# A change to a kernel

A Trainium2 kernel in raw Bass for eight cores. Each change is traced through the code before it is run; then its result is given, and at the end why.

## The inputs

From the reference program:

~~~python
D_MODEL = 1024
BATCH = 1
SEQ = 16384
DEPTH = 1
DEC_BATCH = 128
DEC_SEQ = 8
PAST_LEN = 16384
ATTN_WIDTH = D_MODEL // 2
POOL_WIDTH = D_MODEL - ATTN_WIDTH
HEAD_DIM = 64
N_HEADS = ATTN_WIDTH // HEAD_DIM
N_KV_HEADS = 2
GROUP = N_HEADS // N_KV_HEADS
WINDOW = 128
BLOCK = 128
ROPE_THETA = 10000.0
POOL_WINDOWS = (2, 4, 8, 16)
N_POOL_GROUPS = len(POOL_WINDOWS)
POOL_CG = POOL_WIDTH // N_POOL_GROUPS
POOL_BUF = max(POOL_WINDOWS) - 1
D_FF = 4 * D_MODEL
PLE_DIM = 256
EPS = 1e-6
Q_COLS = N_HEADS * HEAD_DIM
KV_COLS = N_KV_HEADS * HEAD_DIM
IN_COLS = Q_COLS + 2 * KV_COLS + POOL_WIDTH
NEG = -1e30
def setup_inputs(seed: int = 0) -> dict:
    key = jax.random.key(seed)
    ks = jax.random.split(key, 24)
    f32 = jnp.float32
    nrm = lambda k, s: jax.random.normal(k, s, f32)
    gain = lambda k, n: 1.0 + 0.1 * nrm(k, (DEPTH, n))
    return {
        "x_prompt": nrm(ks[0], (BATCH, SEQ, D_MODEL)),
        "x_sample": nrm(ks[1], (DEC_BATCH, DEC_SEQ, D_MODEL)),
        "state_k": nrm(ks[2], (DEPTH, DEC_BATCH, WINDOW, N_KV_HEADS, HEAD_DIM)),
        "state_v": nrm(ks[3], (DEPTH, DEC_BATCH, WINDOW, N_KV_HEADS, HEAD_DIM)),
        "state_pool": nrm(ks[4], (DEPTH, DEC_BATCH, POOL_BUF, POOL_WIDTH)),
        "p_prompt": nrm(ks[5], (DEPTH, BATCH, SEQ, PLE_DIM)),
        "p_sample": nrm(ks[6], (DEPTH, DEC_BATCH, DEC_SEQ, PLE_DIM)),
        "w_in": nrm(ks[7], (DEPTH, D_MODEL, IN_COLS)) * D_MODEL ** -0.5,
        "attn_sinks": 0.5 * nrm(ks[8], (DEPTH, N_HEADS)),
        "pool_w": nrm(ks[9], (DEPTH, N_POOL_GROUPS, POOL_CG, POOL_CG)) * POOL_CG ** -0.5,
        "pool_scale": gain(ks[10], POOL_WIDTH),
        "g_attn_out": gain(ks[11], ATTN_WIDTH),
        "g_pool_out": gain(ks[12], POOL_WIDTH),
        "w_out": nrm(ks[13], (DEPTH, ATTN_WIDTH + POOL_WIDTH, D_MODEL)) * (ATTN_WIDTH + POOL_WIDTH) ** -0.5,
        "g_pre_mix": gain(ks[14], D_MODEL),
        "g_post_mix": gain(ks[15], D_MODEL),
        "g_pre_mlp": gain(ks[16], D_MODEL),
        "g_post_mlp": gain(ks[17], D_MODEL),
        "w_up": nrm(ks[18], (DEPTH, D_MODEL, D_FF)) * D_MODEL ** -0.5,
        "w_down": nrm(ks[19], (DEPTH, D_FF, D_MODEL)) * D_FF ** -0.5,
        "w_ple": nrm(ks[20], (DEPTH, PLE_DIM, D_MODEL)) * PLE_DIM ** -0.5,
        "w_ple_gate": nrm(ks[21], (DEPTH, D_MODEL, D_MODEL)) * D_MODEL ** -0.5,
        "b_ple_gate": 0.01 * nrm(ks[22], (DEPTH, D_MODEL)),
    }
~~~

## The kernel

This version passes the check below. Parts that the changes do not touch are left out, as marked.

~~~python
import math
import numpy as np
import concourse.bass as bass
import concourse.mybir as mybir
from concourse.bass_utils import run_bass_kernel_spmd
F32 = mybir.dt.float32
BF16 = mybir.dt.bfloat16
I32 = mybir.dt.int32
AF = mybir.ActivationFunctionType
ALU = mybir.AluOpType
NCORES = 8
D = 1024
# ... lines 13 to 17 left out
GT = [[0, 1, 17], [2, 3, 4], [5, 6, 7], [8, 9, 10], [11, 12, 13], [14, 15, 16]]
NG = len(GT)
RT = [[t for t in g if t != HALO] for g in GT]
PT_ = [[t for t in g if t not in (HALO, SAMP)] for g in GT]
NC = [128 * len(g) for g in GT]
NR = [128 * len(g) for g in RT]
# ... lines 24 to 27 left out
EOFF = [2 * sum(NR[:g]) for g in range(NG)]
W = 384
UBANK = [5, 6, 3, 4]
# ... lines 31 to 36 stand in the diff
    else:
        out = [(g - 1, GT[g - 1].index(PT_[g - 1][-1]), ("next",))]
# ... lines 39 to 44 left out
def first_part(a, t, f, P, ahead):
    n, nt = len(steps(a)), len(RT[a])
    o = [(P["tab"] if a else TIME["tab0"], ("tab", a, 0)), (P["xm"], ("xm", a, 0)), (P["xm"] + 1, ("xr", a, 0)),
         (P["m2"], ("m2", a, 0)), (P["m2"] + 1, ("mr", a, 0)), (P["m5"], ("m5", a, 0)), (P["m5"] + 1, ("hr", a, 0)),
         (P["v"], ("v", a, 0)), (P["ve"], ("ve", a, 0)), (P["cmP"], ("cmP", a, 0)), (P["cmP"] + 1, ("cpr", a, 0)),
         (P["cmA"], ("cmA", a, 0)), (P["cmA"] + 1, ("car", a, 0))]
    for j, (kind, i) in enumerate((("q", 0), ("q", 1), ("k", 0))):
        o += [(P["q"] + P["q_step"] * j, (kind, a, i)), (P["qr"] + P["q_step"] * j, (kind + "r", a, i))]
    for c in range(8):
        o += [(P["xs"] + P["xs_step"] * c, ("xs", a, c)), (P["h"] + 0.65 * c, ("h", a, c)),
              (P["out"] + P["out_step"] * c, ("out", a, c)), (P["oe"] + P["out_step"] * c, ("oe", a, c)),
              (P["m3"] + P["m3_step"] * c, ("m3", a, c)), (P["m4"] + P["m3_step"] * c, ("m4", a, c)),
              (P["m6"] + 0.65 * c, ("m6", a, c))]
    for c in range(4):
        o += [(P["u"] + P["u_step"] * c, ("u", a, c)), (P["ue"] + P["u_step"] * c, ("ue", a, c)),
              (P["pool"] + P["pool_step"] * c, ("pool", a, c)), (P["pmm"] + P["pmm_step"] * c, ("pmm", a, c)),
              (P["pe"] + P["pmm_step"] * c, ("pe", a, c)), (P["ctP"] + 0.6 * c, ("ct", a, 4 + c)),
              (P["ctA"] + 0.6 * c, ("ct", a, c))]
    for j in range(2 * n):
        q = P["qk"] + P["qk_step"] * j
        o += [(q, ("qk", a, j)), (q + P["ex"], ("ex", a, j)), (q + P["mk"], ("mk", a, j))]
    for i in range(nt):
# ... lines 67 to 72 stand in the diff
        o += [(up + ustep * m, ("up", g, m)), (up + ustep * m + 1.7, ("re", g, m)), (dn + dstep * m / 4, ("down", g, m))]
    for c in range(8):
        o += [(dn + dstep * (c + 1) + 0.4, ("fe", g, c)), (x3 + 1.1 * c, ("x3", g, c)), (x3 + 1.8 + 1.1 * c, ("xb", g, c)),
              (gt + gstep * c, ("gate", g, c)), (gt + gstep * c + 1.7, ("tn", g, c))]
    return o
PACE = {
    "tab": 16.0, "xs": 0.0, "xs_step": 0.88, "xm": 9.5, "h": 11.5, "q": 20.0, "q_step": 3.44, "qr": 18.6, "u": 28.0,
    "u_step": 1.26, "ue": 20.0, "pool": 33.0, "pool_step": 3.72, "v": 29.5, "ve": 30.0, "qk": 37.5, "qk_step": 1.86,
    "ex": 0.0, "mk": 0.0, "pmm": 40.0, "pmm_step": 1.85, "pe": 40.8, "pv": 47.0, "pd": 45.7, "pl": 49.7, "pn": 47.0,
    "ps": 53.0, "pa": 52.5, "pv_step": 5.62, "cmP": 58.5, "ctP": 57.8, "cmA": 68.0, "ctA": 72.3, "out": 72.0,
    "out_step": 1.46, "oe": 78.1, "m2": 93.5, "m3": 94.0, "m3_step": 1.81, "m4": 100.6, "m5": 117.5, "m6": 142.5,
}
PACE0 = {
    "tab": 0.0, "xs": 0.0, "xs_step": 0.85, "xm": 7.5, "h": 8.5, "q": 13.5, "q_step": 4.6, "qr": 15.6, "u": 23.5,
    "u_step": 2.26, "ue": 24.0, "pool": 31.5, "pool_step": 2.05, "v": 35.0, "ve": 37.5, "qk": 36.5, "qk_step": 2.14,
    "ex": 0.7, "mk": 3.0, "pmm": 42.0, "pmm_step": 1.4, "pe": 42.8, "pv": 49.0, "pd": 49.7, "pl": 51.2, "pn": 52.0,
    "ps": 55.0, "pa": 57.0, "pv_step": 3.85, "cmP": 50.5, "ctP": 53.3, "cmA": 67.5, "ctA": 66.8, "out": 70.5,
# ... lines 90 to 100 stand in the diff
    T = TIME
# ... lines 102 to 115 stand in the diff
def pieces(kind):
    return [(g, i) for k, g, i in ORDER if k == kind]
class Signal:
    def __init__(self, nc, ctx, name, events, by=1):
        cm = nc.semaphore("s_" + name)
        self.sem = cm.__enter__()
        ctx.append(cm)
        self.at = {ev: (i + 1) * by for i, ev in enumerate(events)}
        assert len(self.at) == len(events)
        self.last = len(events) * by
def build_nc():
    nc = bass.Bass("TRN2", target_bir_lowering=False)
    def din(name, shape):
        return nc.dram_tensor(name, list(shape), F32, kind="ExternalInput").ap()
    def dout(name, shape):
        return nc.dram_tensor(name, list(shape), F32, kind="ExternalOutput").ap()
    def dscr(name, shape):
        return nc.dram_tensor(name, list(shape), BF16, kind="Internal").ap()
# ... lines 134 to 162 left out
    uout_s = dout("uout_s", [128, 4 * 16 * 23])
    scr = {"out": dscr("scr_out", [2, 128, 4096]), "up": dscr("scr_up", [8, 128, 4096]),
# ... lines 165 to 172 stand in the diff
    sem_ctx = []
    def signal(name, events, by=1):
        return Signal(nc, sem_ctx, name, events, by)
    psc = nc.psum_tensor("ps", [128, 8, 512], F32)
    ps = psc.__enter__()
    arena = nc.sbuf_tensor("arena", [128, 212800], mybir.dt.uint8)
    arena.__enter__()
    BASE = 16512
    top = [BASE]
    def at(name, shape, dt, offset=None):
        size = 4 if dt in (F32, I32) else 2
        for s in shape[1:]:
            size *= s
        size = (size + 31) // 32 * 32
        if offset is None:
            offset = top[0]
            top[0] += size
            assert top[0] <= 16512 + 212800, (name, top[0])
        return nc.alloc_sbuf_tensor_at(name, list(shape), dt, offset=offset)
    xbuf = [at("xbuf%d" % i, [128, 8 * W], F32) for i in range(NX)]
    rot = [at("rot%d" % i, [128, 8 * W], BF16) for i in range(NX)]
    o_ff = top[0]
    ff = at("ff", [128, 8 * W], F32)
    o_h1 = top[0]
    h1T = at("h1T", [128, 32, W], BF16)
    ksT = at("ksT", [128, 2, 16, 128], BF16, o_h1)
    vsT = at("vsT", [128, 16, 128], BF16, o_h1 + 8192)
# ... lines 200 to 205 stand in the diff
    sA_w = at("pwf", [128, 512], F32, o_pt)[:]
    sB_w = at("psf", [128, 512], F32, o_pt + 2048)[:]
    o_rt = top[0]
# ... lines 209 to 224 left out
    sq = [at("sq%d" % i, [128, W], F32) for i in range(3)]
    accX = at("accX", [128, W], F32)
    accP = at("accP", [128, W], F32)
    accB = at("accB", [128, W], F32)
# ... lines 229 to 231 left out
    RX = at("RX", [128, W], F32)
    RA = at("RA", [128, W], F32)
    o_rp = top[0]
# ... lines 235 to 242 stand in the diff
    wp = at("wp", [128, 2, D], BF16)
    pw = at("pw", [128, 512], BF16)
    ring = [at("ring%d" % i, [128, 4096], BF16) for i in range(NRING)]
# ... lines 246 to 250 left out
    gcol = at("gcol", [128, 48], F32)
    bh = at("bh", [128, 8], F32)
    esk = at("esk", [128, 4], F32)
# ... lines 254 to 258 left out
    warm = at("warm", [128, 1], F32)
    kqi = kq[:].bitcast(I32)
# ... lines 261 to 267 stand in the diff
        return x_all(g)[:, :, C0[g]:NC[g]]
    def rot_of(g, n):
        return v8(rot[g % NX], n)
    d_x = [signal("d_x%d" % g, ["in"], 16) for g in range(NG)]
    d_x0 = [signal("d_x0_%d" % j, ["in"], 16) for j in range(2)]
    d_c = {n: signal("d_" + n, ["in"], 16) for n in ("gcol", "invf", "hb", "pw", "psc", "sink", "cnt", "ksT", "vsT",
# ... lines 274 to 286 stand in the diff
        before.append(last[p])
    d_ring = [signal("d_ring%d" % p, [j for j, ev in enumerate(blocks) if place[j] == p and not is_cast(ev)], 16)
              for p in range(NRING + 2)]
    d_cast = [signal("d_cast%d" % p, [j for j, ev in enumerate(blocks) if place[j] == p and is_cast(ev)], 16)
# ... lines 291 to 296 left out
    d_y = signal("d_y", [(g, c) for g in range(NG) for c in range(0, 8, 2)], 16)
# ... lines 298 to 300 left out
    s_tabv = signal("tabv", list(range(11)))
    s_tabs = signal("tabs", ["sin", "cos"])
    s_tab = signal("tab", [(g, s, j) for g, _ in pieces("tab") for s in range(3) for j in range(4)])
    sq_list = [ev for ev in ORDER if ev[0] in ("xs", "pe", "oe", "m4", "fe")]
    ring_sq = [ev for ev in sq_list if ev[2] > 0]
    s_sq = signal("sq", sq_list)
# ... lines 307 to 348 left out
    s_hf = signal("hf", pieces("m6"))
# ... lines 350 to 357 stand in the diff
    s_x3 = signal("x3", pieces("x3"))
    s_x3b = signal("x3b", pieces("xb"))
    s_gate = signal("gate", pieces("gate"))
# ... lines 361 to 367 left out
    def pv_of(g, i):
        roles = steps(g)[i][2]
        if "state" in roles:
            return (g, len(RT[g]) - 1)
# ... lines 372 to 383 stand in the diff
    def mlp_free(ev):
        n = mlp.index(ev) - 3
        if n < 0:
            return s_init, 1
# ... lines 388 to 395 stand in the diff
    def stat_free(ev):
        n = stat.index(ev) - 1
# ... lines 398 to 400 left out
        sig = dict(xm=s_xr, cmP=s_cpr, cmA=s_car, m2=s_mr, m5=s_hr, dm=s_fr)[k]
        return sig, sig.at[g, "ln"]
    def slot_free(e, j):
# ... lines 404 to 417 stand in the diff
    def add_sq(e, ev, n):
        if ev[2] == 1:
            e.wait_ge(s_sq.sem, s_sq.at[ev[0], ev[1], 0])
# ... lines 421 to 427 stand in the diff
    with nc.Block() as block:
        @block.tensor
        def _(e):
            def stat_mm(ev, acc, n, sig):
                free, value = stat_free(ev)
                e.wait_ge(free.sem, value)
                e.matmul(ps[:, 7, 0:n], lhsT=ones_f[:], rhs=acc[:, 0:n], start=True, stop=True).then_inc(sig.sem, 1)
            def ring_wait(ev):
                j = blocks.index(ev)
                landed = (d_cast if is_cast(ev) else d_ring)[place[j]]
                e.wait_ge(landed.sem, landed.at[j])
                return ring[place[j]]
            e.wait_ge(s_init.sem, s_init.at["onesb"])
            for kind, g, i in ORDER:
                N, M = NC[g], NR[g]
                if kind == "xm":
                    e.wait_ge(s_acc.sem, s_acc.at["xs", g, 7])
                    stat_mm((kind, g), accX, N, s_xm)
                elif kind in ("q", "k"):
                    pair = 5 if (kind, i) == ("q", 1) else 3
                    if kind == "k":
                        e.wait_ge(s_rope.sem, s_rope.at["qr", g, 0, 3])
# ... lines 450 to 453 left out
                    for ab in range(2):
                        if g == 0:
                            e.wait_ge(d_wi[a + ab].sem, 16)
                        for k in range(8):
                            e.wait_ge(s_h.sem, s_h.at[g, k])
                            last = e.matmul(ps[:, pair + ab, 0:N - lo], lhsT=wi[:, a + ab, k, :],
                                            rhs=rot_of(g, N)[:, k, lo:N], start=(k == 0), stop=(k == 7))
                    last.then_inc(s_qp.sem, 1)
                elif kind == "u":
                    e.wait_ge(s_rope.sem, s_rope.at["qr" if i < 2 else "kr", g, 1 if i < 2 else 0, 3])
                    if g == 0:
                        e.wait_ge(d_wi[6 + i].sem, 16)
                    for k in range(8):
                        last = e.matmul(ps[:, UBANK[i], 0:N], lhsT=wi[:, 6 + i, k, :], rhs=rot_of(g, N)[:, k, :],
                                        start=(k == 0), stop=(k == 7))
                    last.then_inc(s_u.sem, 1)
                elif kind == "v":
# ... lines 471 to 473 left out
                    for s in range(3):
                        for k in range(8):
                            last = e.matmul(ps[:, 5, s * 128:(s + 1) * 128],
# ... lines 477 to 523 left out
                elif kind == "pv":
# ... lines 525 to 559 left out
                    else:
                        kg, slot, _ = steps(g)[i]
                        v_pre = vE[kg % 2][:, slot, :]
                        for s, buf, vv in ((0, pt_own, v_own), (1, pt_pre, v_pre)):
                            for gk in range(2):
                                last = e.matmul(o4(6, gk), lhsT=vv[:, 64 * gk:64 * gk + 64], rhs=wts(buf, gk, s),
# ... lines 566 to 588 left out
                elif kind == "out":
                    buf = ring_wait(("out", g, i // 4))
                    if i >= 4:
                        e.wait_ge(s_oev.sem, s_oev.at[g, i - 4])
                        e.wait_ge(s_sq.sem, s_sq.at["oe", g, i - 4])
# ... lines 594 to 599 left out
                    for j, k in enumerate(CT):
                        if i == 0:
                            e.wait_ge(s_ct.sem, s_ct.at[g, k])
                        last = e.matmul(ps[:, 3 + i % 4, 0:M],
                                        lhsT=buf[:, (i % 4) * 1024 + k * 128:(i % 4) * 1024 + k * 128 + 128],
                                        rhs=v8(catT, M)[:, k, :], start=(j == 0), stop=(j == 7))
                    last.then_inc(s_out.sem, 1)
                elif kind == "m2":
                    e.wait_ge(s_acc.sem, s_acc.at["oe", g, 7])
                    stat_mm((kind, g), accP, M, s_m2)
                elif kind == "m5":
                    e.wait_ge(s_acc.sem, s_acc.at["m4", g, 7])
# ... lines 612 to 620 stand in the diff
                    e.wait_ge(free.sem, value)
                    for k in range(8):
                        last = e.matmul(ps[:, mlp_bank((kind, g, i)), 0:M],
                                        lhsT=buf[:, k * 512 + (i % 4) * 128:k * 512 + (i % 4) * 128 + 128],
# ... lines 625 to 643 stand in the diff
                    free, value = mlp_free(("gate", g, i))
                    e.wait_ge(free.sem, value)
                    for k in range(8):
                        if i == 0:
                            e.wait_ge(s_x3b.sem, s_x3b.at[g, k])
                        last = e.matmul(ps[:, mlp_bank(("gate", g, i)), 0:M],
                                        lhsT=buf[:, (i % 4) * 1024 + k * 128:(i % 4) * 1024 + k * 128 + 128],
                                        rhs=rot_of(g, M)[:, k, :], start=(k == 0), stop=(k == 7))
                    last.then_inc(s_gate.sem, 1)
                    free, value = mlp_free(("ple", g, i))
                    e.wait_ge(free.sem, value)
# ... lines 655 to 657 left out
                    for k in range(2):
                        last = e.matmul(ps[:, mlp_bank(("ple", g, i)), 0:M], lhsT=wp[:, k, i * 128:(i + 1) * 128],
                                        rhs=(peT5 if g == NG - 1 else peT)[:, k * M:(k + 1) * M], start=(k == 0), stop=(k == 1))
                    last.then_inc(s_ple.sem, 1)
        @block.scalar
        def _(e):
            def rstd(n, dim, out, sig, g):
                e.activation(out=out[:, 0:n], in_=ps[:, 7, 0:n], func=AF.Ln, scale=1.0 / dim,
                             bias=eps_t[:, 0:1]).then_inc(sig.sem, 1)
                e.wait_ge(sig.sem, sig.at[g, "ln"])
                e.activation(out=out[:, 0:n], in_=out[:, 0:n], func=AF.Exp, scale=-0.5).then_inc(sig.sem, 1)
            def square(ev, src, n):
                if ev[2]:
                    j = ring_sq.index(ev)
                    if j >= 3:
                        e.wait_ge(s_acc.sem, s_acc.at[ring_sq[j - 3]])
                e.activation(out=sq_of(ev)[:, 0:n], in_=src, func=AF.Square).then_inc(s_sq.sem, 1)
# ... lines 675 to 679 left out
            for kind, g, i in ORDER:
                N, M = NC[g], NR[g]
# ... lines 682 to 723 left out
                            e.wait_ge(d_c["us"].sem, 16)
# ... lines 725 to 790 left out
                elif kind == "oe":
                    e.wait_ge(s_out.sem, s_out.at[g, i])
                    e.activation(out=v8(mixb, M)[:, i, :], in_=ps[:, 3 + i % 4, 0:M], func=AF.Copy).then_inc(s_oev.sem, 1)
# ... lines 794 to 805 left out
                elif kind == "re":
                    n = pieces("re").index((g, i))
                    e.wait_ge(s_up.sem, s_up.at[g, i])
                    if n >= 3:
# ... lines 810 to 826 stand in the diff
                    e.wait_ge(s_dm.sem, s_dm.at[g])
                    if g:
                        e.wait_ge(s_fx.sem, s_fx.at[g - 1, 7])
                    rstd(M, D, RF, s_fr, g)
                elif kind == "xb":
                    e.wait_ge(s_x3.sem, s_x3.at[g, i])
                    e.activation(out=rot_of(g, M)[:, i, :], in_=v8(ff_of(g), M)[:, i, :], func=AF.Copy).then_inc(s_x3b.sem, 1)
                elif kind == "tn":
                    e.wait_ge(s_gate.sem, s_gate.at[g, i])
                    n = pieces("tn").index((g, i))
                    if n >= 2:
                        e.wait_ge(s_y.sem, s_y.at[pieces("tn")[n - 2]])
                    else:
                        e.wait_ge(s_prep.sem, s_prep.at["bh"])
                        e.wait_ge(s_tabv.sem, s_tabv.last)
                        e.wait_ge(s_tabs.sem, s_tabs.last)
# ... lines 843 to 845 left out
        def _(e):
            def trailing(g, c, src, ta, tb, size, first):
# ... lines 848 to 854 left out
                for st in range(c + 1):
                    dst = ta if st % 2 == 0 else tb
# ... lines 857 to 878 left out
            for kind, g, i in ORDER:
                N, M = NC[g], NR[g]
# ... lines 881 to 928 left out
                            e.wait_ge(d_c["gcol"].sem, 16)
# ... lines 930 to 1034 left out
                elif kind == "ct":
# ... lines 1036 to 1043 left out
                    e.scalar_tensor_tensor(out=v, in0=v, scalar=gcol[:, 16 + i:17 + i], in1=(RP if i >= 4 else RA)[:, 0:M],
                                           op0=ALU.mult, op1=ALU.mult).then_inc(s_ct.sem, 1)
                elif kind == "m3":
# ... lines 1047 to 1049 left out
                    e.scalar_tensor_tensor(out=v, in0=v, scalar=gcol[:, 24 + i:25 + i], in1=RX[:, 0:M], op0=ALU.mult,
                                           op1=ALU.mult).then_inc(s_mx.sem, 1)
                elif kind == "m6":
                    if i == 0:
                        e.wait_ge(s_hr.sem, s_hr.at[g, "exp"])
                        e.wait_ge(s_vp.sem, s_vp.at[g])
                    e.scalar_tensor_tensor(out=rot_of(g, M)[:, i, :], in0=x_real(g)[:, i, :], scalar=gcol[:, 8 + i:9 + i],
# ... lines 1057 to 1079 stand in the diff
                    t = th[pieces("tn").index((g, i)) % 2][:, 0:M]
                    e.scalar_tensor_tensor(out=t, in0=t, scalar=1.0, in1=ps[:, mlp_bank(("ple", g, i)), 0:M], op0=ALU.add,
                                           op1=ALU.mult).then_inc(s_mul.sem, 1)
        @block.gpsimd
        def _(e):
            def load_pe(g):
                e.dma_start(out=(peT5 if g == NG - 1 else peT)[:, 0:2 * NR[g]], in_=pein[:, EOFF[g]:EOFF[g] + 2 * NR[g]]).then_inc(d_pe.sem, 16)
# ... lines 1087 to 1094 left out
            e.dma_start(out=ksT[:].rearrange("p a b k -> p (a b k)"), in_=sk_t[:, :]).then_inc(d_c["ksT"].sem, 16)
            e.dma_start(out=vsT[:].rearrange("p b d -> p (b d)"), in_=sv_t[:, :]).then_inc(d_c["vsT"].sem, 16)
# ... lines 1097 to 1103 stand in the diff
            seq = [p for p in ORDER if p[0] in ("out", "up", "down", "gate")]
# ... lines 1105 to 1112 stand in the diff
                    slot_free(e, j)
# ... lines 1114 to 1124 stand in the diff
                    if (kind, g, i) == ("fe", NG - 1, 0):
                        e.wait_ge(s_x2.sem, s_x2.at[g, 7])
# ... lines 1127 to 1149 left out
                elif kind == "m3":
                    e.wait_ge(s_mx.sem, s_mx.at[g, i])
                    v = x_real(g)[:, i, :]
                    e.tensor_tensor(out=v, in0=v, in1=v8(mixb, M)[:, i, :], op=ALU.add).then_inc(s_x2.sem, 1)
                elif kind == "x3":
# ... lines 1155 to 1160 stand in the diff
                    v = v8(ff_of(g), M)[:, i, :]
                    t = th[pieces("tn").index((g, i)) % 2][:, 0:M]
                    e.tensor_tensor(out=v, in0=v, in1=t, op=ALU.add).then_inc(s_y.sem, 1)
                    if i % 2:
                        e.wait_ge(s_y.sem, s_y.at[g, i])
                        e.dma_start(out=y[:, YOFF[g] + (i - 1) * M:YOFF[g] + (i + 1) * M],
                                    in_=ff_of(g)[:, (i - 1) * M:(i + 1) * M]).then_inc(d_y.sem, 16)
# ... lines 1168 to 1171 left out
        def _(e):
            def load_x(g):
                if g >= NX:
                    e.wait_ge(s_x3.sem, s_x3.at[g - NX, 7])
                e.dma_start(out=xbuf[g % NX][:, 0:8 * NC[g]],
                            in_=xin[:, XOFF[g]:XOFF[g] + 8 * NC[g]]).then_inc(d_x[g].sem, 16)
# ... lines 1178 to 1185 stand in the diff
            e.dma_start(out=sB_w, in_=pool_scale.partition_broadcast(128)).then_inc(d_c["psc"].sem, 16)
            e.dma_start(out=esk[:], in_=sinks[:, :]).then_inc(d_c["sink"].sem, 16)
            e.dma_start(out=hb[:], in_=hbias[:, :]).then_inc(d_c["hb"].sem, 16)
            e.dma_start(out=invcnt_b[:].rearrange("p g t -> p (g t)"),
                        in_=invcnt.partition_broadcast(128)).then_inc(d_c["cnt"].sem, 16)
            e.dma_start(out=us[:].rearrange("p c b t -> p (c b t)"), in_=sp_t[:, :]).then_inc(d_c["us"].sem, 16)
# ... lines 1192 to 1199 stand in the diff
                    e.wait_ge(s_rope.sem, s_rope.at["kr", g, 0, 7])
                    for gk in range(2):
                        e.dma_start(out=out[gk, :, :],
                                    in_=src[64 * gk:64 * gk + 32].rearrange("p a t -> p (a t)")).then_inc(d_kv[g].sem, 16)
# ... lines 1204 to 1208 left out
                    else:
                        e.dma_start(out=uout_s[:, :],
                                    in_=us[:].rearrange("p c b t -> p (c b t)")).then_inc(d_uo[0].sem, 16)
                elif kind == "old":
                    e.dma_start(out=kold_s[:, :, :], in_=sk_raw[:, 8:128, :]).then_inc(d_old.sem, 16)
                    e.dma_start(out=vold_s[:, :, :], in_=sv_raw[:, 8:128, :]).then_inc(d_old.sem, 16)
                elif (kind, g, i // 4) in blocks:
# ... lines 1216 to 1222 stand in the diff
                        nblk += 1
                elif kind == "x3" and i == 7 and g + NX < NG:
                    load_x(g + NX)
            e.wait_ge(d_old.sem, d_old.last)
            for g in KOUT:
                e.wait_ge(d_kv[g].sem, d_kv[g].last)
                e.wait_ge(d_uo[g].sem, d_uo[g].last)
            e.wait_ge(d_y.sem, d_y.last)
# ... lines 1231 to 1362 left out
~~~

## The check

Each version is built for the chip and then run in the instruction-level simulator with its race detector on. The run must end, and the outputs must be finite and agree with the reference within bounds. A version can fail by a data race, a semaphore race, a deadlock, NaN or inf, wrong values, a read of memory that it has not written, or a refusal by the build. The simulator fills memory that was never written with NaN and refuses most reads of bytes that still belong to an earlier tile.

## Change 1, to the kernel above

~~~diff
--- before.py
+++ after.py
@@ -31,6 +31,7 @@
 NRING = 3
 NX = 3
 CT = [4, 5, 6, 7, 0, 1, 2, 3]
+MERGED = (0, 1)
 def steps(g):
     if g == 0:
         out = [(0, 0, ("next",))]
@@ -67,6 +68,30 @@
         for kind in ("pv", "pd", "pl", "pn", "ps", "pa"):
             o.append((P[kind] + P["pv_step"] * i, (kind, a, i)))
     return [(t + f * u - (ahead if p[0] in ("xs", "xm", "xr", "h") else 0), p) for u, p in o]
+def merged_part():
+    T = TIME
+    o = []
+    for m in range(32):
+        for g in MERGED:
+            if m < 16:
+                ahead = g == 0 and m < 12
+                u = T["mu0"] + T["mus0"] * m if ahead else T["mu1"] + T["mus1"] * m + 0.4 * g
+            else:
+                u = T["mu2"] + T["mus2"] * (m - 16) + 0.45 * T["mus2"] * g
+            o += [(u, ("up", g, m)), (u + 1.7, ("re", g, m))]
+    for h in range(2):
+        for c in range(8):
+            for g in MERGED:
+                d = T["md%d" % h] + T["mds"] * (c + 0.4 * g)
+                o += [(d, ("down", g, 16 * h + 2 * c)), (d + 0.25 * T["mds"], ("down", g, 16 * h + 2 * c + 1)),
+                      (d + 0.5 * T["mds"] + 0.4, ("fa" if h == 0 else "fe", g, c))]
+    for g in MERGED:
+        x3, gt = T["mx3"] + T["mx3s"] * g, T["mgt"] + T["mgts"] * g
+        o += [(x3 - 2.5, ("dm", g, 0)), (x3 - 1.5, ("fr", g, 0))]
+        for c in range(8):
+            o += [(x3 + 1.1 * c, ("x3", g, c)), (x3 + 1.8 + 1.1 * c, ("xb", g, c)),
+                  (gt + T["mgs"] * c, ("gate", g, c)), (gt + T["mgs"] * c + 1.7, ("tn", g, c))]
+    return o
 def second_part(g, up, ustep, dn, dstep, x3, gt, gstep):
     o = [(x3 - 2.5, ("dm", g, 0)), (x3 - 1.5, ("fr", g, 0))]
     for m in range(32):
@@ -90,11 +115,12 @@
     "out_step": 1.27, "oe": 73.6, "m2": 84.5, "m3": 86.0, "m3_step": 1.95, "m4": 89.6, "m5": 109.5, "m6": 113.0,
 }
 TIME = {
-    "a1": 70.0, "f1": 1.02, "a2": 140.0, "f2": 1.0, "a": 32.5, "f": 1.09, "cm": 46.5, "esk": 27.5, "pwp": 33.0,
+    "a1": 70.0, "f1": 0.9, "a2": 168.0, "f2": 1.22, "a": (18.0, -4.0, -10.0), "f": (0.74, 0.88, 0.92), "cm": 46.5, "esk": 27.5, "pwp": 33.0,
     "p1": 4.0, "p2": 0.0, "p": 8.0, "wpl": 135.5, "wpp": 226.5, "so": 105.5, "tbs": 13.1, "tbc": 13.2, "tab0": 13.9,
-    "old": 790.0, "up0": 124.0, "us0": 1.73, "dn0": 190.0, "ds0": 6.0, "x30": 241.0, "gt0": 252.0, "gs0": 2.15,
-    "s1": 241.0, "period": 129.0, "us": 1.36, "dn": 43.0, "ds": 8.0, "x3": 113.0, "gt": 121.5, "gs": 1.34,
-    "us4": 0.93, "dn4": 34.0, "ds4": 5.37, "x34": 94.9, "gt4": 191.0, "gs4": 1.13, "s5": 87.0, "us5": 1.02,
+    "old": 790.0, "mu0": 124.0, "mus0": 1.9, "mu1": 174.0, "mus1": 1.6, "md0": 203.0, "mds": 5.6, "mu2": 248.0,
+    "mus2": 2.7, "md1": 291.5, "mx3": 340.0, "mx3s": 9.5, "mgt": 357.0, "mgts": 17.0, "mgs": 1.9,
+    "s1": 337.0, "period": 129.0, "us": 1.36, "dn": 43.0, "ds": 8.0, "x3": 113.0, "gt": 121.5, "gs": 1.34,
+    "gt4": 227.0, "gs4": 1.13, "us5": 1.02,
     "dn5": 62.5, "ds5": 2.35, "x35": 102.9, "gt5": 118.5, "gs5": 1.35,
 }
 def order():
@@ -102,14 +128,13 @@
     o = first_part(0, 0, 1.0, PACE0, 0) + first_part(1, T["a1"], T["f1"], PACE0, T["p1"]) + first_part(2, T["a2"], T["f2"], PACE0, T["p2"])
     o += [(T["cm"] + 9 * j, ("cm", 0, j)) for j in range(4)]
     o += [(T[k], (k, 0, 0)) for k in ("wpl", "wpp", "so", "old", "esk", "pwp", "tbs", "tbc")]
-    o += second_part(0, T["up0"], T["us0"], T["dn0"], T["ds0"], T["x30"], T["gt0"], T["gs0"])
-    for g in range(1, 4):
-        s = T["s1"] + T["period"] * (g - 1)
-        o += second_part(g, s, T["us"], s + T["dn"], T["ds"], s + T["x3"], s + T["gt"], T["gs"])
-        o += first_part(g + 2, s + T["a"], T["f"], PACE, T["p"])
+    o += merged_part()
+    for n, g in enumerate(range(2, 5)):
+        s = T["s1"] + T["period"] * n
+        gt, gs = (s + T["gt"], T["gs"]) if g < 4 else (s + T["gt4"], T["gs4"])
+        o += second_part(g, s, T["us"], s + T["dn"], T["ds"], s + T["x3"], gt, gs)
+        o += first_part(g + 1, s + T["a"][n], T["f"][n], PACE, T["p"])
     s = T["s1"] + 3 * T["period"]
-    o += second_part(4, s, T["us4"], s + T["dn4"], T["ds4"], s + T["x34"], s + T["gt4"], T["gs4"])
-    s += T["s5"]
     o += second_part(5, s, T["us5"], s + T["dn5"], T["ds5"], s + T["x35"], s + T["gt5"], T["gs5"])
     return [p for _, p in sorted(o, key=lambda e: e[0])]
 ORDER = order()
@@ -165,8 +190,20 @@
            "down": dscr("scr_dn", [8, 128, 4096]), "gate": dscr("scr_gate", [2, 128, 4096])}
     full = {"out": w_out, "up": w_up, "down": w_down, "gate": w_gate}
     conv = [(k, b) for k, n in (("out", 2), ("up", 8), ("down", 8), ("gate", 2)) for b in range(n)]
-    def cast_src(k, b):
-        return full[k][b].rearrange("p (c n) -> p c n", c=2)
+    def first_use(k, b, of):
+        if k == "down":
+            h, c = b // 4, 2 * (b % 4)
+            return of[k][c:c + 2, :, 2048 * h:2048 * h + 2048].rearrange("c p n -> p c n")
+        return of[k][b].rearrange("p (c n) -> p c n", c=2)
+    def in_memory(k, b, of):
+        if k == "down":
+            h, c = b // 4, 2 * (b % 4)
+            return of[k][c:c + 2, :, 2048 * h:2048 * h + 2048].rearrange("c p (q n) -> (c p) q n", q=2)
+        return of[k][b].rearrange("p (c n) -> (p c) n", c=4)
+    def written(k, g, b):
+        if k == "down" and g not in MERGED:
+            return [d_cv[k, b // 2], d_cv[k, 4 + b // 2]]
+        return [d_cv[k, b]]
     def is_cast(ev):
         return ev[1] == 0 and (ev[0], ev[2]) not in MEM
     MEM = [("down", 6), ("down", 7), ("gate", 0), ("gate", 1)]
@@ -200,6 +237,10 @@
     us = at("us", [128, 4, 16, 23], F32, o_h1 + 12288)
     kfs = at("kfs", [128, 2, 128], F32, o_h1 + 18176)
     vfs = at("vfs", [128, 128], F32, o_h1 + 19200)
+    h1a = at("h1a", [128, 16, 256], BF16, o_h1)
+    h1b = at("h1b", [128, 16, W], BF16, o_h1 + 8192)
+    ff0 = at("ff0", [128, 8 * 256], F32, o_h1 + 16384)
+    part0 = at("part0", [128, 4 * 256], F32, o_h1 + 20480)
     o_pt = top[0]
     PT = [at("PT%d" % i, [128, 4, 2, 2, 128], BF16) for i in range(3)]
     mixb = at("mixb", [128, 8 * W], F32, o_pt)
@@ -235,8 +276,10 @@
     RP = at("RP", [128, W], F32)
     kf = at("kf", [128, 2, 128], F32, o_rp)
     RF = at("RF", [128, W], F32)
+    o_th = top[0]
     th = [at("th%d" % i, [128, W], F32) for i in range(2)]
     peT = at("peT", [128, 2 * W], BF16)
+    part1 = at("part1", [128, 4 * 256], F32, o_th)
     peT5 = at("peT5", [128, 2 * W], BF16, o_pt)
     hr = [at("hr%d" % i, [128, W], BF16) for i in range(3)]
     wi = at("wi", [128, 11, 8, 128], BF16)
@@ -261,7 +304,15 @@
     def v8(buf, n):
         return buf[:, 0:8 * n].rearrange("p (k n) -> p k n", k=8)
     def ff_of(g):
-        return xbuf[(g - 2) % NX] if g == NG - 1 else ff
+        return xbuf[(g - 2) % NX] if g == NG - 1 else ff if g else ff0
+    def ff_sum(g, c):
+        if g == 0:
+            return (part0 if c < 4 else part1)[:, (c % 4) * 256:(c % 4) * 256 + 256]
+        return v8(ff_of(g), NR[g])[:, c, :]
+    def h1_of(g, k):
+        if g in MERGED:
+            return (h1b if g else h1a)[:, k % 16, :]
+        return h1T[:, k, 0:NR[g]]
     def x_all(g):
         return v8(xbuf[g % NX], NC[g])
     def x_real(g):
@@ -274,13 +325,18 @@
                                                     "us", "wp", "pos")}
     d_wi = [signal("d_wi%d" % i, ["in"], 16) for i in range(11)]
     d_cv = {ev: signal("d_cv_%s%d" % ev, ["in"], 16) for ev in conv}
-    blocks = [(k, g, b // 4) for k, g, b in ORDER
-              if k in ("out", "up", "down", "gate") and b % 4 == 0]
+    def block_of(k, g, i):
+        return k, (0 if g in MERGED and k in ("up", "down") else g), i // 4
+    def last_of(j):
+        k, g, b = blocks[j]
+        return k, (MERGED[-1] if g in MERGED and k in ("up", "down") else g), 4 * b + 3
+    blocks = [block_of(k, g, b) for k, g, b in ORDER
+              if k in ("out", "up", "down", "gate") and b % 4 == 0 and block_of(k, g, b)[1] == g]
+    EARLY = {("out", 0, 0): 0, ("out", 0, 1): 4, ("up", 0, 0): 3, ("up", 0, 1): 2, ("up", 0, 2): 1, ("out", 1, 0): 0,
+             ("out", 1, 1): 4}
     place, before = [], []
     for j, (k, g, b) in enumerate(blocks):
-        free = list(range(NRING))
-        if (k == "up" and g == 0) or (k == "out" and g < 2):
-            free = [0, 1] + ([] if 4 in place else [4]) + [3, 2]
+        free = [EARLY[k, g, b]] if (k, g, b) in EARLY else list(range(NRING))
         last = {p: max([n for n in range(j) if place[n] == p], default=-1) for p in free}
         p = min(free, key=lambda q: last[q])
         place.append(p)
@@ -350,8 +406,10 @@
     s_up = signal("up", pieces("up"))
     s_relu = signal("relu", pieces("re"))
     s_h1 = signal("h1", pieces("re"))
-    s_dn = signal("dn", pieces("fe"))
-    s_ffc = signal("ffc", pieces("fe"))
+    s_dn = signal("dn", [(g, c if k == "fa" else 8 + c) for k, g, c in ORDER if k in ("fa", "fe")])
+    s_ffa = signal("ffa", pieces("fa"))
+    s_ffm = signal("ffm", [ev for ev in pieces("fe") if ev[0] in MERGED])
+    s_ffc = signal("ffc", [ev for ev in pieces("fe") if ev[0] not in MERGED])
     s_dm = signal("dm", [g for g, _ in pieces("dm")])
     s_fr = signal("fr", [(g, f) for g, _ in pieces("fr") for f in ("ln", "exp")])
     s_fx = signal("fx", pieces("x3"))
@@ -372,12 +430,19 @@
         if "next" in roles:
             return (g, i)
         return (g, i - 1)
-    def acc_of(kind):
+    def acc_of(kind, g):
+        if kind == "fe" and g == 0:
+            return RF
         return {"xs": accX, "fe": accB}.get(kind, accP)
     def sq_of(ev):
-        return acc_of(ev[0]) if ev[2] == 0 else sq[ring_sq.index(ev) % 3]
-    mlp = [(k, g, i // 4 if k == "down" else i) for kk, g, i in ORDER for k in ((kk, "ple") if kk == "gate" else (kk,))
-           if k in ("up", "gate", "ple") or (k, i % 4) == ("down", 0)]
+        return acc_of(ev[0], ev[1]) if ev[2] == 0 else sq[ring_sq.index(ev) % 3]
+    def down_at(g, i):
+        if g in MERGED:
+            return i // 2, 8 * (i % 2), 16 * (i // 16), 16
+        return 8 + i // 4, 8 * (i % 4), 0, 32
+    mlp = [(k, g, down_at(g, i)[0] if k == "down" else i) for kk, g, i in ORDER
+           for k in ((kk, "ple") if kk == "gate" else (kk,))
+           if k in ("up", "gate", "ple") or (k == "down" and down_at(g, i)[1] == 0)]
     stat = [(k, g) for k, g, _ in ORDER if k in ("xm", "cmP", "cmA", "m2", "m5", "dm")]
     def mlp_bank(ev):
         return mlp.index(ev) % 3
@@ -388,8 +453,12 @@
         k, g, i = mlp[n]
         if k == "up":
             return s_relu, s_relu.at[g, i]
+        if k == "down" and i < 8:
+            return s_ffa, s_ffa.at[g, i]
+        if k == "down" and g in MERGED:
+            return s_ffm, s_ffm.at[g, i - 8]
         if k == "down":
-            return s_sq, s_sq.at["fe", g, i]
+            return s_sq, s_sq.at["fe", g, i - 8]
         if k == "gate":
             return s_tanh, s_tanh.at[g, i]
         return s_mul, s_mul.at[g, i]
@@ -404,14 +473,14 @@
         if before[j] >= 0:
             block_done(e, before[j])
     def block_done(e, j):
-        k, g, b = blocks[j]
+        k, g, i = last_of(j)
         if k == "down":
-            e.wait_ge(s_dn.sem, s_dn.at[g, b])
+            e.wait_ge(s_dn.sem, s_dn.at[g, down_at(g, i)[0]])
         else:
             sig = dict(up=s_up, gate=s_gate, out=s_out)[k]
-            e.wait_ge(sig.sem, sig.at[g, 4 * b + 3])
+            e.wait_ge(sig.sem, sig.at[g, i])
         if is_cast(blocks[j]):
-            e.wait_ge(d_cv[k, b].sem, 16)
+            e.wait_ge(d_cv[k, blocks[j][2]].sem, 16)
     def load_x0(e, j):
         part = slice(4 * j * NC[0], 4 * (j + 1) * NC[0])
         e.dma_start(out=xbuf[0][:, part], in_=xin[:, part]).then_inc(d_x0[j].sem, 16)
@@ -421,7 +490,7 @@
         elif ev[2] > 1:
             e.wait_ge(s_acc.sem, s_acc.at[ev[0], ev[1], ev[2] - 1])
         if ev[2]:
-            a = acc_of(ev[0])
+            a = acc_of(ev[0], ev[1])
             e.wait_ge(s_sq.sem, s_sq.at[ev])
             e.tensor_tensor(out=a[:, 0:n], in0=a[:, 0:n], in1=sq_of(ev)[:, 0:n],
                             op=ALU.add).then_inc(s_acc.sem, 1)
@@ -612,9 +681,9 @@
                     stat_mm((kind, g), accP, M, s_m5)
                 elif kind == "dm":
                     e.wait_ge(s_acc.sem, s_acc.at["fe", g, 7])
-                    stat_mm((kind, g), accB, M, s_dm)
+                    stat_mm((kind, g), acc_of("fe", g), M, s_dm)
                 elif kind == "up":
-                    buf = ring_wait(("up", g, i // 4))
+                    buf = ring_wait(block_of("up", g, i))
                     if i == 0:
                         e.wait_ge(s_hf.sem, s_hf.at[g, 7])
                     free, value = mlp_free((kind, g, i))
@@ -625,19 +694,20 @@
                                         rhs=rot_of(g, M)[:, k, :], start=(k == 0), stop=(k == 7))
                     last.then_inc(s_up.sem, 1)
                 elif kind == "down":
-                    c, part = divmod(i, 4)
-                    bank = mlp_bank((kind, g, c))
-                    if part == 0:
-                        ring_wait(("down", g, c))
-                        free, value = mlp_free((kind, g, c))
+                    d, k0, kb, nk = down_at(g, i)
+                    bank = mlp_bank((kind, g, d))
+                    if k0 == 0:
+                        ring_wait(block_of("down", g, i))
+                        free, value = mlp_free((kind, g, d))
                         e.wait_ge(free.sem, value)
-                    buf = ring[place[blocks.index(("down", g, c))]]
-                    for k in range(8 * part, 8 * part + 8):
-                        if c == 0:
-                            e.wait_ge(s_h1.sem, s_h1.at[g, k])
-                        last = e.matmul(ps[:, bank, 0:M], lhsT=buf[:, k * 128:(k + 1) * 128],
-                                        rhs=h1T[:, k, 0:M], start=(k == 0), stop=(k == 31))
-                    if part == 3:
+                    buf = ring[place[blocks.index(block_of("down", g, i))]]
+                    col = 128 * nk * (d % 2) if g in MERGED else 0
+                    for k in range(k0, k0 + 8):
+                        if d % 8 == 0:
+                            e.wait_ge(s_h1.sem, s_h1.at[g, kb + k])
+                        last = e.matmul(ps[:, bank, 0:M], lhsT=buf[:, col + k * 128:col + (k + 1) * 128],
+                                        rhs=h1_of(g, kb + k), start=(k == 0), stop=(k == nk - 1))
+                    if k0 + 8 == nk:
                         last.then_inc(s_dn.sem, 1)
                 elif kind == "gate":
                     buf = ring_wait(("gate", g, i // 4))
@@ -810,17 +880,27 @@
                         e.wait_ge(s_h1.sem, s_h1.at[pieces("re")[n - 3]])
                     e.activation(out=hr[n % 3][:, 0:M], in_=ps[:, mlp_bank(("up", g, i)), 0:M],
                                  func=AF.Relu).then_inc(s_relu.sem, 1)
+                elif kind == "fa":
+                    e.wait_ge(s_dn.sem, s_dn.at[g, i])
+                    if i == 0 and g:
+                        block_done(e, max(j for j in range(len(blocks)) if place[j] == 3))
+                    if (g, i) == (0, 4):
+                        e.wait_ge(s_tabv.sem, s_tabv.last)
+                        e.wait_ge(s_tabs.sem, s_tabs.last)
+                    e.activation(out=ff_sum(g, i), in_=ps[:, mlp_bank(("down", g, i)), 0:M],
+                                 func=AF.Copy).then_inc(s_ffa.sem, 1)
+                elif kind == "fe" and g in MERGED:
+                    e.wait_ge(s_ffm.sem, s_ffm.at[g, i])
+                    square(ev, ff_sum(g, i), M)
                 elif kind == "fe":
-                    e.wait_ge(s_dn.sem, s_dn.at[g, i])
-                    bank = mlp_bank(("down", g, i))
+                    e.wait_ge(s_dn.sem, s_dn.at[g, 8 + i])
+                    bank = mlp_bank(("down", g, 8 + i))
                     if i == 0 and g == NG - 1:
                         e.wait_ge(s_x3.sem, s_x3.at[g - 2, 7])
                         e.wait_ge(s_dm.sem, s_dm.at[g - 1])
-                    elif i == 0 and g:
+                    elif i == 0:
                         e.wait_ge(d_y.sem, d_y.at[g - 1, 6])
                         e.wait_ge(s_dm.sem, s_dm.at[g - 1])
-                    elif i == 0:
-                        block_done(e, max(j for j in range(len(blocks)) if place[j] == 3))
                     e.activation(out=v8(ff_of(g), M)[:, i, :], in_=ps[:, bank, 0:M], func=AF.Copy).then_inc(s_ffc.sem, 1)
                     square(ev, ps[:, bank, 0:M], M)
                 elif kind == "fr":
@@ -1057,23 +1137,35 @@
                                            in1=RA[:, 0:M], op0=ALU.mult, op1=ALU.mult).then_inc(s_hf.sem, 1)
                 elif kind == "re":
                     n = pieces("re").index((g, i))
-                    if i == 0 and g:
-                        e.wait_ge(s_dn.sem, s_dn.at[g - 1, 7])
-                    elif i == 0:
+                    if i == 0 and g in MERGED:
                         e.wait_ge(s_pvn.sem, s_pvn.at[0, 1])
                         e.wait_ge(s_pool.sem, s_pool.at[0, 3, npool(0, 3) - 1])
-                    if (g, i) == (0, 16):
+                    elif i == 0:
+                        e.wait_ge(s_dn.sem, s_dn.at[g - 1, 15])
+                    if i == 16 and g in MERGED:
+                        e.wait_ge(s_dn.sem, s_dn.at[g, 7])
+                    if (g, i) == (1, 5):
                         e.wait_ge(d_kv[0].sem, d_kv[0].last)
                         e.wait_ge(d_uo[0].sem, 16)
+                    if (g, i) == (2, 21):
+                        e.wait_ge(d_y.sem, d_y.at[0, 6])
                     h = hr[n % 3][:, 0:M]
                     e.wait_ge(s_relu.sem, s_relu.at[g, i])
-                    e.tensor_tensor(out=h1T[:, i, 0:M], in0=h, in1=h, op=ALU.mult).then_inc(s_h1.sem, 1)
+                    e.tensor_tensor(out=h1_of(g, i), in0=h, in1=h, op=ALU.mult).then_inc(s_h1.sem, 1)
+                elif kind == "fe" and g in MERGED:
+                    e.wait_ge(s_dn.sem, s_dn.at[g, 8 + i])
+                    e.wait_ge(s_ffa.sem, s_ffa.at[g, i])
+                    e.tensor_tensor(out=ff_sum(g, i), in0=ps[:, mlp_bank(("down", g, 8 + i)), 0:M], in1=ff_sum(g, i),
+                                    op=ALU.add).then_inc(s_ffm.sem, 1)
                 elif kind == "x3":
                     if i == 0:
                         e.wait_ge(s_fr.sem, s_fr.at[g, "exp"])
-                    v = v8(ff_of(g), M)[:, i, :]
-                    e.scalar_tensor_tensor(out=v, in0=v, scalar=gcol[:, 32 + i:33 + i], in1=RF[:, 0:M], op0=ALU.mult,
-                                           op1=ALU.mult).then_inc(s_fx.sem, 1)
+                    if g == 0 and i == 0:
+                        e.wait_ge(s_dn.sem, s_dn.at[MERGED[-1], 15])
+                    elif g == 0 and i >= 4:
+                        e.wait_ge(s_fx.sem, s_fx.at[g, i - 4])
+                    e.scalar_tensor_tensor(out=v8(ff_of(g), M)[:, i, :], in0=ff_sum(g, i), scalar=gcol[:, 32 + i:33 + i],
+                                           in1=RF[:, 0:M], op0=ALU.mult, op1=ALU.mult).then_inc(s_fx.sem, 1)
                 elif kind == "tn":
                     e.wait_ge(s_tanh.sem, s_tanh.at[g, i])
                     e.wait_ge(s_ple.sem, s_ple.at[g, i])
@@ -1097,7 +1189,7 @@
             def cast(j):
                 k, _, b = blocks[j]
                 e.dma_start(out=ring[place[j]][:].rearrange("p (c n) -> p c n", c=2),
-                            in_=cast_src(k, b)).then_inc(d_cast[place[j]].sem, 16)
+                            in_=first_use(k, b, full)).then_inc(d_cast[place[j]].sem, 16)
             for j in range(len(blocks)):
                 if is_cast(blocks[j]) and before[j] < 0:
                     cast(j)
@@ -1105,8 +1197,7 @@
             casts = {}
             for j in range(len(blocks)):
                 if is_cast(blocks[j]) and before[j] >= 0:
-                    k, g, b = blocks[before[j]]
-                    casts.setdefault(seq[seq.index((k, g, 4 * b + 3)) + 2], []).append(j)
+                    casts.setdefault(seq[seq.index(last_of(before[j])) + 2], []).append(j)
             for kind, g, i in ORDER:
                 M = NR[g]
                 for j in casts.get((kind, g, i), []):
@@ -1114,11 +1205,9 @@
                     cast(j)
                 if kind == "cm":
                     k, b = MEM[i]
-                    e.dma_start(out=scr[k][b].rearrange("p (c n) -> (p c) n", c=4),
-                                in_=full[k][b].rearrange("p (c n) -> (p c) n", c=4)).then_inc(d_cv[k, b].sem, 16)
+                    e.dma_start(out=in_memory(k, b, scr), in_=in_memory(k, b, full)).then_inc(d_cv[k, b].sem, 16)
                 elif kind == "wpl":
                     e.dma_start(out=wp[:].rearrange("p k n -> p (k n)"), in_=w_ple[:, :]).then_inc(d_c["wp"].sem, 16)
-                    load_pe(0)
                 elif kind == "xs" and g:
                     add_sq(e, (kind, g, i), NC[g])
                 elif kind in ("pe", "oe", "m4", "fe"):
@@ -1155,6 +1244,8 @@
                     e.wait_ge(s_fx.sem, s_fx.at[g, i])
                     v = v8(ff_of(g), M)[:, i, :]
                     e.tensor_tensor(out=v, in0=v, in1=x_real(g)[:, i, :], op=ALU.add).then_inc(s_x3.sem, 1)
+                    if (g, i) == (0, 7):
+                        load_pe(0)
                 elif kind == "tn":
                     e.wait_ge(s_mul.sem, s_mul.at[g, i])
                     e.wait_ge(s_x3b.sem, s_x3b.at[g, i])
@@ -1178,8 +1269,13 @@
             def fetch(j):
                 k, g, b = blocks[j]
                 slot_free(e, j)
-                e.wait_ge(d_cv[k, b].sem, 16)
-                e.dma_start(out=ring[place[j]][:], in_=scr[k][b, :, :]).then_inc(d_ring[place[j]].sem, 16)
+                for cv in written(k, g, b):
+                    e.wait_ge(cv.sem, 16)
+                if (k, g) == ("down", 0):
+                    src, dst = first_use(k, b, scr), ring[place[j]][:].rearrange("p (c n) -> p c n", c=2)
+                else:
+                    src, dst = scr[k][b, :, :], ring[place[j]][:]
+                e.dma_start(out=dst, in_=src).then_inc(d_ring[place[j]].sem, 16)
             load_x0(e, 0)
             e.dma_start(out=gcol[:], in_=gcols[:, :]).then_inc(d_c["gcol"].sem, 16)
             e.dma_start(out=sA_w, in_=pool_w[:, :]).then_inc(d_c["pw"].sem, 16)
@@ -1192,8 +1288,8 @@
             load_x(1)
             nblk = 0
             for kind, g, i in ORDER:
-                if (kind, g, i) == ("up", 0, 5):
-                    block_done(e, place.index(4))
+                if (kind, g) == ("m2", 1):
+                    block_done(e, blocks.index(("out", 1, 1)))
                     load_x(2)
                 elif (kind, g) in (("so", 0), ("ve", NG - 1)):
                     out, src = (kout_p, kf) if g else (knew_s, kfs)
@@ -1216,7 +1312,8 @@
                     j = blocks.index((kind, g, i // 4))
                     if i % 4 == 0 and is_cast((kind, g, i // 4)):
                         e.wait_ge(d_cast[place[j]].sem, d_cast[place[j]].at[j])
-                        e.dma_start(out=scr[kind][i // 4, :, :], in_=ring[place[j]][:]).then_inc(d_cv[kind, i // 4].sem, 16)
+                        e.dma_start(out=first_use(kind, i // 4, scr),
+                                    in_=ring[place[j]][:].rearrange("p (c n) -> p c n", c=2)).then_inc(d_cv[kind, i // 4].sem, 16)
                     while nblk < len(blocks) and before[nblk] < j:
                         if not is_cast(blocks[nblk]):
                             fetch(nblk)
~~~

### Trace

1. The hunks in order.
- `MERGED = (0, 1)`; `merged_part` interleaves up, re, down, fa and fe of groups 0 and 1, and also places their x3 and gate.
- `TIME`/`order`: `"a": (18.0, -4.0, -10.0)`, `"f": (0.74, 0.88, 0.92)`, `"s1": 337.0`; the first part of group g+1 now lies beside the second part of g. `PACE` is unchanged.
- `first_use`, `in_memory`, `written`: layouts of w_down blocks and scratch.
- `h1a`, `h1b`, `ff0`, `part0` over h1T; `part1` over th/peT; `ff_sum`, `h1_of`.
- `block_of`, `last_of`, `EARLY`: ring sharing by both groups.
- `s_dn`, `s_ffa`, `s_ffm`, `s_ffc`; `acc_of` uses RF for fe of group 0; `down_at` is new, `mlp`, `mlp_free` redefined.
- Tensor: down in two halves of 16 k. Scalar: fa, merged fe. Vector: merged fe, new waits in re and x3. GpSimd: casts, `load_pe(0)` moved. Sync: fetch, store, `load_x(2)` moved.

2. Bytes relative to o_h1: h1a is 16·256·2 = 8192, so 0..8192. h1b is 12288, so 8192..20480. ff0 is 16384..24576 and part0 20480..24576. Does ff0 overwrite live h1b? x3 (0,0) waits `s_dn.at[MERGED[-1], 15]`, the last h1b read. ff0 chunk 4 lands on part0 chunk 0, and `s_fx.at[g, i - 4]` is waited first. Closed.

3. part1 takes 4096 bytes; th gives 3072 and peT 1536. peT is loaded after GpSimd has waited `s_fx.at[0, 7]`. th is first written by tn (0,0), behind gate (0,0), which waits every `s_x3b`, hence every group 0 x3. The earlier table users are waited at fa (0,4). Closed.

4. Down layout. Block b covers output chunks 2(b%4) and the next, half b//4. For i = 2, d = 1, `col` = 2048, k0 = 0, kb = 0. For i = 31, d = 15, col = 2048, k0 = 8, kb = 16. `first_use` supplies 2048 columns per chunk, so the slices agree. For g ≥ 2, block b = 5 needs cv 2 and cv 6, which hold chunk 5's two halves; `written` names them. Closed.

5. s_dn order. Down (0,2c+1) is at d+1.4 and (1,2c+1) at d+3.64; the fa events are at d+3.2 and d+5.44. The sequences are the same, so the counts match. Ring place 3 and ff: fa (1,0) waits the last place 3 block. `load_x(2)` waits out (1,1), the last place 4 block. Both close.

6. Bank waits inside the merged part. For up (1,m), m ≥ 12, at t+0.4, three back is up (0,m-1), whose re is at t+0.1: earlier. For m ≥ 16 the re is a full 1.0 before t. Down (1,c+1) at t+7.84 needs fa (0,c) at t+3.2. No cycle among these.

7. Now the mixed region at s = 337. Every engine runs `for kind, g, i in ORDER`, so the position of an item is its queue place on each engine. Times for `first_part(3, 355, 0.74, PACE, 8)`:
- ("ue",3,0): 355 + 0.74·20 = 369.80.
- ("u",3,0): 355 + 0.74·28 = 375.72.
PACE puts the evacuation of u ahead of the matmul of u. An engine that reaches ue therefore stalls until TensorE reaches u. Does TensorE need that engine between the two places?

8. Which engine runs ue? The lines are left out. The result is in PSUM, so GpSimd is excluded by the Trainium skill's PSUM page; ScalarE or VectorE remains. The scalar block waits `d_c["us"]` in its left-out part, and us takes the sample's u, which points to ScalarE. Both are tested below.

9. Items near 369.8. Ups of group 2 are at 337 + 1.36m: up23 368.28, up24 369.64, up25 371.00. Gates of group 0 are at 357 + 1.9c: gate6 368.40, gate7 370.30; tn6 is at 370.10. The `mlp` sequence is up23, gate6, ple6, up24, gate7, ple7, up25.
- gate7 takes the bank of the item three back, gate6, so `mlp_free` returns `s_tanh.at[0, 6]`.
- ple7 takes the bank of ple6, so it waits `s_mul.at[0, 6]`.

10. With ue on ScalarE: the queue has ue (3,0) at 369.80 and then tn (0,6) at 370.10. ue waits for u (3,0), which stands at 375.72 on TensorE behind gate7 at 370.30. gate7 waits for tanh (0,6), which is behind ue. The cycle is closed.

11. With ue on VectorE: ue at 369.80 stands before the tn (0,6) multiply at 370.10; ple7 waits that multiply, and u (3,0) is behind ple7. It is a cycle again, though only 0.3 apart.

12. Is that one accident of spacing? Next period, s = 466, t = 462, f = 0.88: ue (4,0) is at 479.60, u (4,0) at 486.64. Group 3 ups: up10 479.60, up13 483.68. up13 needs relu 10, at 481.30. On ScalarE relu 10 is behind ue, and u is behind up13: a cycle. On VectorE: up15 at 486.40 needs relu 12, which waits `s_h1` of re 9; re 9 is at 479.94, behind ue on VectorE. A cycle as well.

13. A count against the passing code: there t = s + 32.5, f = 1.09 gives ue at s+54.3 and u at s+63.0. Ups and re end by s+43.9. Down block 2 at s+59 takes the bank of up31, already released; down 3 at s+67 is past u. So early ue was harmless there, and the new start values remove the property.

14. Can anything let u run early? The order is a sort by time over one list, and TensorE issues from it; its reordering pulls only LDWEIGHTS ahead, and MATMULs stay in program order. ScalarE and VectorE queues are strict FIFO. Nothing printed moves ue behind u. Only the left-out ue branch could, and it must wait for s_u before it reads the bank.

15. Weighing. The buffers, ring sharing and layouts close on printed waits. The queue cycle of steps 9 to 12 involves no timing luck: it is fixed in the instruction order, and it is met before any output check. The remaining uncertainty is the unseen ue branch. The forecast is a hang around the gates of group 0, with ue (3,0) waiting on a matmul that cannot issue.

Verdict before the run: it deadlocks (chance of passing: 27 in 100).

### Result

The version deadlocked.

~~~text
DeadlockException: Deadlock detected!
simulate(): machine quiescent with 5 timeline(s) still parked — deadlock:
  Core 0: PL waits for ACT, ACT waits for SP, SP waits for PL.
  Core 0: PL is stuck at I-11212 (EventSemaphore, just before kernel.py:495): s_sq (Sem174) is 100 and must be >= 101. ACT I-7722 (Activation, kernel.py:744) would add 1, but comes 2 instructions after I-7720, where ACT is stuck; 115 more instructions would add to it.
  Core 0: ACT is stuck at I-7720 (EventSemaphore, just before kernel.py:744): s_d_x3 (Sem103) is 0 and must be >= 16. SP I-11996 (DMACopy, kernel.py:1267) would add 16, but comes 1 instruction after I-11995, where SP is stuck.
  Core 0: SP is stuck at I-11995 (EventSemaphore, just before kernel.py:1267): s_x3 (Sem223) is 7 and must be >= 8. PL I-11216 (TensorTensor, kernel.py:1246) would add 1, but comes 4 instructions after I-11212, where PL is stuck; 40 more instructions would add to it.
  Core 0: PE is stuck at I-2735 (EventSemaphore, just before kernel.py:692): s_relu (Sem214) is 71 and must be >= 72. ACT I-7734 (Activation, kernel.py:881) would add 1, but comes 14 instructions after I-7720, where ACT is stuck; 120 more instructions would add to it.
  Core 0: DVE is stuck at I-9831 (EventSemaphore, just before kernel.py:1154): s_relu (Sem214) is 71 and must be >= 72. ACT I-7734 (Activation, kernel.py:881) would add 1, but comes 14 instructions after I-7720, where ACT is stuck; 120 more instructions would add to it.
~~~

## Trying a fix

PL's s_sq 101 is xs (3,0): ACT waits there for d_x3, SP for x3 (0,7), PL at xs (3,1). The change gives xs (3,1) 355 - 8 + 0.65 = 347.65, but x3 (0,7) 347.7. Three more inversions follow. re (2,21), 367.26, waits for y (0,6), issued at tn (0,7), 372; fe (2,0), 388.4, waits for tn (1,7), 389. h (3), 355.5, rewrites rot[0], read by gate (0,7), 370.3; any wait is left out. Steps 9 to 12 give ue. The repair must order loads, readers and producers first: group 3 loses its lead of 8, the merged gates come earlier and closer, and qr and ue follow q and u. Moving all of group 3 instead would delay its m6 towards or past up (3,0).

~~~diff
--- before.py
+++ after.py
@@ -102,6 +102,6 @@
     return o
 PACE = {
-    "tab": 16.0, "xs": 0.0, "xs_step": 0.88, "xm": 9.5, "h": 11.5, "q": 20.0, "q_step": 3.44, "qr": 18.6, "u": 28.0,
-    "u_step": 1.26, "ue": 20.0, "pool": 33.0, "pool_step": 3.72, "v": 29.5, "ve": 30.0, "qk": 37.5, "qk_step": 1.86,
+    "tab": 16.0, "xs": 0.0, "xs_step": 0.88, "xm": 9.5, "h": 11.5, "q": 20.0, "q_step": 3.44, "qr": 21.0, "u": 28.0,
+    "u_step": 1.26, "ue": 28.6, "pool": 33.0, "pool_step": 3.72, "v": 29.5, "ve": 30.0, "qk": 37.5, "qk_step": 1.86,
     "ex": 0.0, "mk": 0.0, "pmm": 40.0, "pmm_step": 1.85, "pe": 40.8, "pv": 47.0, "pd": 45.7, "pl": 49.7, "pn": 47.0,
     "ps": 53.0, "pa": 52.5, "pv_step": 5.62, "cmP": 58.5, "ctP": 57.8, "cmA": 68.0, "ctA": 72.3, "out": 72.0,
@@ -117,7 +117,7 @@
 TIME = {
     "a1": 70.0, "f1": 0.9, "a2": 168.0, "f2": 1.22, "a": (18.0, -4.0, -10.0), "f": (0.74, 0.88, 0.92), "cm": 46.5, "esk": 27.5, "pwp": 33.0,
-    "p1": 4.0, "p2": 0.0, "p": 8.0, "wpl": 135.5, "wpp": 226.5, "so": 105.5, "tbs": 13.1, "tbc": 13.2, "tab0": 13.9,
+    "p1": 4.0, "p2": 0.0, "p": (0.0, 8.0, 8.0), "wpl": 135.5, "wpp": 226.5, "so": 105.5, "tbs": 13.1, "tbc": 13.2, "tab0": 13.9,
     "old": 790.0, "mu0": 124.0, "mus0": 1.9, "mu1": 174.0, "mus1": 1.6, "md0": 203.0, "mds": 5.6, "mu2": 248.0,
-    "mus2": 2.7, "md1": 291.5, "mx3": 340.0, "mx3s": 9.5, "mgt": 357.0, "mgts": 17.0, "mgs": 1.9,
+    "mus2": 2.7, "md1": 291.5, "mx3": 340.0, "mx3s": 9.5, "mgt": 350.0, "mgts": 17.0, "mgs": 1.6,
     "s1": 337.0, "period": 129.0, "us": 1.36, "dn": 43.0, "ds": 8.0, "x3": 113.0, "gt": 121.5, "gs": 1.34,
     "gt4": 227.0, "gs4": 1.13, "us5": 1.02,
@@ -134,5 +134,5 @@
         gt, gs = (s + T["gt"], T["gs"]) if g < 4 else (s + T["gt4"], T["gs4"])
         o += second_part(g, s, T["us"], s + T["dn"], T["ds"], s + T["x3"], gt, gs)
-        o += first_part(g + 1, s + T["a"][n], T["f"][n], PACE, T["p"])
+        o += first_part(g + 1, s + T["a"][n], T["f"][n], PACE, T["p"][n])
     s = T["s1"] + 3 * T["period"]
     o += second_part(5, s, T["us5"], s + T["dn5"], T["ds5"], s + T["x35"], s + T["gt5"], T["gs5"])
~~~

xs (3,0) moves to 355, behind x3 (0,7). Gate (0,0) at 350 follows xb (0,7) at 349.5, and gate (0,7) at 361.2 precedes xm (3) at 362.03. tn (0,7) at 362.9 and tn (1,7) at 379.9 precede their waiters. Past the blocks in `EARLY`, each ring block still ends before the third block after it starts. The risk is left-out attention branches whose early places meet the ups of groups 3 and 4, or a race hidden until now. Chance of passing: 64 in 100.

The patched version passed the check.

The pass confirms that the printed cycle is gone; the patched version was not run on a chip. It cures the fault by real order. The inversions at re (2,21) and fe (2,0) follow from printed lines, but no run met them. What the patch does for h (3), `qr` and `ue` rests on left-out lines. No hunk was tested alone. Given up are group 3's lead of 8 and the later, wider spacing of the merged gates.

## Why change 1 failed

The deciding rule comes from the code and the message: each engine walks `ORDER` and blocks at its waits, so a release must not stand, on its own engine, behind work that in turn waits for that release, directly or through other engines. Before the change xs (3,0) lay at 241 + 32.5 - 8 = 265.5, after x3 (0,7) at 248.7. The Trainium skill's strict FIFO queues for ScalarE and GpSimdE mean that a chip would hang too (not run).

The trace in hindsight. The outcome was reached by a wrong cause. The trace rested on `ue` and `u`, and never tested xs (3,0) against `load_x(3)` and x3 (0,7). Step 15 is false: "a hang around the gates of group 0, with ue (3,0) waiting". ACT stops at xs (3,0), at 347.00, before ue at 369.80 and before gate (0,0) at 357.

Step 6 is false at m = 12. Group 0 ran ahead only to up (0,11) at 144.9, so three back from up (1,12) at 193.6 is up (1,10), not up (0,11). Its re is at 192.1, so the wait is still harmless. It is false at m = 16 too: three back from up (1,16) at 249.2 is the group 0 `down` entry with d = 7, at 242.2, and not up (0,15). Its fa (0,7) is at 245.4, so that wait is harmless as well.

Steps 8, 10, 11 and 12 rest on the left-out ue branch. Their cycle stays unsettled: the failing run ended earlier, and the patched version puts ue at 28.6, after u at 28.0. Step 13 tested only ue for the new start values. Step 9 listed the late gates and tn of group 0, but did not compare them with re (2,21), which waits for the store of y (0,6).

To carry over. When start times move in a schedule that every engine walks in order, compare the first use of each reloaded buffer, here xs (g,0) and (g,1), with the last release that its load waits for, here x3 (g-3,7), on all engines involved. Do the same for each overwrite that waits for a store, here re (2,21) and tn (0,7).
